# A change to a kernel

A Trainium2 kernel in Tile. Each change is traced through the code before it is run; then its result is given, and at the end why.

## The inputs

From the reference program:

~~~python
D_MODEL = 2048
BATCH = 1
SEQ = 256
DEPTH = 1
CHUNK = 64
N_MEM = 256
HG_WIDTH = D_MODEL // 2
HG_KDIM = 128
HG_HEADS = HG_WIDTH // HG_KDIM
HG_VDIM = HG_WIDTH // HG_HEADS
LRU_WIDTH = D_MODEL // 2
LRU_BLOCKS = 8
LRU_BLOCK = LRU_WIDTH // LRU_BLOCKS
CONV_WIDTH = 4
LRU_C = 8.0
XA_HEADS = 4
XA_HEAD_DIM = D_MODEL // XA_HEADS
D_FF = 256 * ((8 * D_MODEL // 3 + 255) // 256)
N_BRANCH = 2
IN_COLS = 4 * HG_WIDTH + 2 * LRU_WIDTH + N_BRANCH * D_MODEL
EPS = 1e-6
kernel_name = 'hybrid_hgrn2_rglru_gated_merge_macaron'
~~~

The reference program's inputs, by name, type and shape:

~~~text
x: float32 [1, 256, 2048]
mem: float32 [1, 256, 2048]
ffn1_norm: float32 [1, 2048]
ffn1_w_up: float32 [1, 2048, 11264]
ffn1_w_down: float32 [1, 5632, 2048]
mix_norm: float32 [1, 2048]
w_in: float32 [1, 2048, 10240]
b_gate: float32 [1, 2, 2048]
hgrn_lb_logits: float32 [2, 1024]
hgrn_norm: float32 [1, 1024]
conv_w: float32 [1, 4, 1024]
conv_b: float32 [1, 1024]
lru_wa: float32 [1, 8, 128, 128]
lru_ba: float32 [1, 1024]
lru_wx: float32 [1, 8, 128, 128]
lru_bx: float32 [1, 1024]
lru_lambda: float32 [1, 1024]
w_branch_a: float32 [1, 1024, 2048]
w_branch_b: float32 [1, 1024, 2048]
w_out: float32 [1, 2048, 2048]
xattn_norm: float32 [1, 2048]
mem_norm: float32 [1, 2048]
xattn_wq: float32 [1, 2048, 2048]
xattn_wkv: float32 [1, 2048, 4096]
xattn_wo: float32 [1, 2048, 2048]
ffn2_norm: float32 [1, 2048]
ffn2_w_up: float32 [1, 2048, 11264]
ffn2_w_down: float32 [1, 5632, 2048]
final_norm: float32 [2048]
~~~

## The kernel

This version passes the check below. Parts that the changes do not touch are left out, as marked.

~~~python
from contextlib import ExitStack, contextmanager
from itertools import count
import concourse.bass as bass
import concourse.tile as tile
from concourse import mybir
from concourse._compat import with_exitstack
F32 = mybir.dt.float32
F32R = mybir.dt.float32r
ACT = mybir.ActivationFunctionType
ALU = mybir.AluOpType
P = 128
T = 256
D = 2048
KT = D // P
DFF = 5632
FT = DFF // P
NG = DFF // 512
EPS = 1e-6
HEADS = 4
HD = D // HEADS
LEVELS = [1, 2, 4, 8, 16, 32, 64]
BACC = {"dynamic_dma_scratch_size": 1024}
VEC = {}
_at = 0
for _name, _n in [
    ("ffn1_norm", 16), ("mix_norm", 16), ("xattn_norm", 16), ("mem_norm", 16),
    ("ffn2_norm", 16), ("hgrn_norm", 8), ("lb0", 8), ("lb1", 8), ("lam", 8), ("conv_w", 32),
    ("conv_b", 8), ("ba", 8), ("bx", 8),
    ("ident", P), ("masks", 32 + 16 * 5),
]:
    VEC[_name] = (_at, _n)
    _at += _n
NVEC = _at
PAD = 16
def ffn_order():
    out, down = [("plain", 0, p) for p in range(8)], [("down", 0, 1, c, 0) for c in range(4)]
    for g in range(1, NG):
        if g < 3:
            out += [(("mixed", "fast")[p % 2], g, p) for p in (0, 1, 2, 3, 5, 4, 7, 6)]
        else:
            out += [("mixed" if p in (0, 6) else "fast", g, p) for p in (1, 3, 0, 4, 2, 6, 5, 7)]
        if g > 2 and g % 2:
            down = [("down", g - 2, 2, c, b) for c in range(4) for b in (g - 2, g - 1)]
        n = 2 if g < 3 else 4
        out, down = out + down[:n], down[n:]
    return out + [("down", NG - 2, 2, c, b) for c in range(4) for b in (NG - 2, NG - 1)]
@with_exitstack
def block_kernel(ctx: ExitStack, tc: tile.TileContext, xT, xin, memT, vec, gfin, bgate, lruw, wu1, wd1, win, wv,
                 wg, wab, wout, wq, wk, wvm, wo, wu2, wd2, out_):
    nc = tc.nc
    pe, dve, act, sp = nc.tensor, nc.vector, nc.scalar, nc.sync
    def pool(name, bufs, **kw):
        return ctx.enter_context(tc.tile_pool(name=name, bufs=bufs, **kw))
    const = pool("const", 1)
    rawp = pool("raw", 3)
    hp = pool("h", 3)
    lp = pool("l", 3)
    slots = pool("slots", 24)
    small = pool("small", 2)
    psum = pool("psum", 8, space=bass.MemoryType.PSUM)
    scoped = {}
    @contextmanager
    def scope(**pools):
        with ExitStack() as inner:
            for name, bufs in pools.items():
                scoped[name] = inner.enter_context(tc.tile_pool(name=name, bufs=bufs, reuse_waits="tile"))
            yield
            scoped.clear()
    def slot(dt=F32, name="slot"):
        return slots.tile([P, 1024], dt, name=name, tag="slot")
    def t1(name="t1"):
        return scoped["tmp"].tile([P, T], F32, name=name, tag="t1")
    def bank(name="acc"):
        return psum.tile([P, 512], F32, name=name, tag="acc")
    vt = const.tile([P, NVEC], F32, name="vt")
    small_n = VEC["ident"][0]
    act.dma_start(vt[:, :small_n], vec[:, :small_n])
    def col(name, i=0, n=1):
        a = VEC[name][0] + i
        return vt[:, a:a + n]
    ones = const.tile([P, P], F32, name="ones")
    dve.memset(ones, 1.0)
    warm = bank("warm")
    for _ in range(16):
        pe.matmul(warm[:, :P], ones, ones, start=True, stop=True)
    eps = const.tile([P, 1], F32, name="eps")
    act.activation(eps, ones[:, :1], ACT.Copy, scale=EPS)
    xt = [const.tile([P, 4 * T], F32, name=f"x{q}") for q in range(4)]
    x = [xt[k // 4][:, (k % 4) * T:(k % 4 + 1) * T] for k in range(KT)]
    ident = col("ident", 0, P)
    done = {}
    def split(h, l, raw):
        done["high"] = act.activation(h, raw, ACT.Copy).ins
        done["low"] = dve.tensor_tensor(out=l, in0=raw, in1=h.bitcast(F32), op=ALU.subtract).ins
    def split_tiles():
        return hp.tile([P, 2048], F32R, name="h", tag="h"), lp.tile([P, 2048], F32R, name="l", tag="l")
    plan, ahead = [], []
    orders = dict.fromkeys(("ffn1", "ffn2"), ffn_order())
    def plan_ffn(name, wu, wd):
        for e in orders[name]:
            src = wd[e[4], e[3]] if e[0] == "down" else wu[e[1], e[2]]
            kind = "fast" if e[0] == "fast" else "added" if e[0] == "mixed" and e[1] > 2 else "plain"
            plan.append(((name,) + e, src, kind))
    def plan_columns(name, w, which):
        plan.extend(((name, i), w[i], "plain") for i in which)
    def plan_rows(name, w, g):
        plan.extend(((name, g, kq), w[g, kq], "plain") for kq in range(w.shape[1]))
    plan_ffn("ffn1", wu1, wd1)
    for hf in range(2):
        for base in (8, 0):
            plan_columns("in", win, range(base + hf * 4, base + hf * 4 + 4))
        plan_rows("v", wv, hf)
        plan_columns("in", win, range(16 + hf * 4, 20 + hf * 4))
    for hf in range(2):
        for base in (24, 32):
            plan_columns("in", win, range(base + hf * 4, base + hf * 4 + 4))
    for name, w, n in (("gate", wg, 8), ("ab", wab, 8), ("out", wout, 4)):
        for g in range(n):
            plan_rows(name, w, g)
    plan_columns("q", wq, range(KT))
    plan_columns("k", wk, range(KT))
    for name, w in (("mv", wvm), ("o", wo)):
        for g in range(4):
            plan_rows(name, w, g)
    plan_ffn("ffn2", wu2, wd2)
    head, rest = [], {}
    planned = count()
    in_turn = ExitStack()
    def weights(*key):
        while plan and len(ahead) < 2:
            i = next(planned)
            k, src, kind = plan.pop(0)
            if i == 0:
                in_turn.enter_context(tc.manual_schedule(engines={sp.engine, act.engine, dve.engine}))
            if i < len(head):
                head[i]()
            if plan and plan[0][2] == "added":
                begun.append(begin_added(plan[0][1]))
            ahead.append((k, prepare(src, kind, 4 if i < 4 else 1)))
            if i in rest:
                rest[i]()
            if i == 7:
                in_turn.close()
        k, w = ahead.pop(0)
        assert k == key, (k, key)
        return w
    begun = []
    def begin_added(src):
        raw = rawp.tile([P, 2048], F32, name="raw", tag="raw")
        l = lp.tile([P, 2048], F32R, name="l", tag="l")
        sp.dma_start(raw, src)
        act.activation(l, raw, ACT.Copy, scale=-1.0)
        nc.gpsimd.dma_start(l, raw, accum_op=ALU.add)
        return raw, l
    def prepare(src, kind, cuts=1):
        if kind == "added":
            raw, l = begun.pop(0)
            h = hp.tile([P, 2048], F32R, name="h", tag="h")
            done["high"] = act.activation(h, raw, ACT.Copy).ins
            return h, l
        raw = rawp.tile([P, 2048], F32, name="raw", tag="raw")
        n = 2048 // cuts
        if kind == "plain":
            h, l = split_tiles()
            for a in range(0, 2048, n):
                sp.dma_start(raw[:, a:a + n], src[:, a:a + n])
                split(h[:, a:a + n], l[:, a:a + n], raw[:, a:a + n])
            return h, l
        sp.dma_start(raw, src)
        td = scoped["wide"].tile([P, 2048], F32, name="td", tag="wide")
        two = [v[:, a:a + 1024].rearrange("p (i n) -> p i n", i=2) for v, a in ((td, 0), (raw, 512))]
        dve.tensor_tensor(out=two[0], in0=raw[:, None, :512].broadcast_to([P, 2, 512]), in1=two[1], op=ALU.subtract)
        dve.tensor_tensor(out=td[:, 1024:1536], in0=raw[:, 1024:1536], in1=td[:, :512], op=ALU.subtract)
        dve.tensor_tensor(out=td[:, 1536:], in0=raw[:, 1536:], in1=td[:, 1024:1536], op=ALU.subtract)
        h, l = split_tiles()
        split(h[:, 512:], l[:, 512:], raw[:, 512:])
        th = hp.tile([P, 2048], F32R, name="h", tag="h")
        tl = scoped["wide"].tile([P, 2048], F32R, name="tl", tag="wide")
        for a in (0, 1024):
            split(th[:, a:a + 1024], tl[:, a:a + 1024], td[:, a:a + 1024])
        return (h, l), (th, tl)
    def product(xs, w, late=()):
        acc = bank()
        h, l = w
        def high(ks):
            for k in ks:
                pe.matmul(acc, h[:, k * P:(k + 1) * P], xs[k], start=k == 0, stop=False)
        def low(ks):
            for k in ks:
                done["product"] = pe.matmul(acc[:, :T], l[:, k * P:(k + 1) * P], xs[k][:, :T], start=False,
                                            stop=k == KT - 1).ins
        high(range(KT - 4))
        was_late = bool(late)
        if was_late:
            flush(late)
            low(range(KT - 4))
        high(range(KT - 4, KT))
        low(range(KT - 4 if was_late else 0, KT))
        return acc
    def rows_product(accs, xs, w, k0, first, last):
        terms = [(xs[k0 + j], t, j) for j in range(4) for t in range(2)]
        h, l = ([v[:, j * 512:(j + 1) * 512] for j in range(4)] for v in w)
        for x, t, j in terms:
            pe.matmul(accs[t], x[:, t * P:][:, :P], h[j], start=first and j == 0, stop=False)
            pe.matmul(accs[t], x[:, T + t * P:][:, :P], h[j], start=False, stop=False)
        for x, t, j in terms:
            done["product"] = pe.matmul(accs[t], x[:, t * P:][:, :P], l[j], start=False, stop=last and j == 3).ins
    def flush(late):
        while late:
            late.pop(0)()
    def summed(acc, out=None, by=None):
        lo = t1("lo")
        act.activation(lo, acc[:, T:], ACT.Copy)
        out = t1("sum") if out is None else out
        dve.tensor_tensor(out=out, in0=acc[:, :T], in1=lo, op=ALU.add)
        if by is not None:
            dve.tensor_tensor(out=out, in0=out, in1=by, op=ALU.mult)
        return out
    class Operands:
        def __init__(self):
            self.tiles = []
            self.cur = None
        def new(self):
            if len(self.tiles) % 2 == 0:
                self.cur = slot(F32R, "ops")
            t = self.cur[:, (len(self.tiles) % 2) * 512:][:, :512]
            self.tiles.append(t)
            return t
        def add(self, src, gain=None):
            t = self.new()
            if gain is None:
                act.activation(t[:, :T], src, ACT.Copy)
                dve.tensor_tensor(out=t[:, T:], in0=src, in1=t[:, :T].bitcast(F32), op=ALU.subtract)
            else:
                act.activation(t[:, :T], src, ACT.Copy, scale=gain)
                dve.scalar_tensor_tensor(out=t[:, T:], in0=src, scalar=gain, in1=t[:, :T].bitcast(F32),
                                         op0=ALU.mult, op1=ALU.subtract)
            return t
        def add_two(self, acc):
            a = self.new()
            self.new()
            ov = self.cur.rearrange("p (z s c) -> p z s c", z=2, s=2)
            av = acc.rearrange("p (z c) -> p z c", z=2)
            act.activation(ov[:, :, 0], av, ACT.Copy)
            dve.tensor_tensor(out=ov[:, :, 1], in0=av, in1=ov[:, :, 0].bitcast(F32), op=ALU.subtract)
    class Squares:
        def __init__(self):
            self.ss = None
        def add(self, src):
            if self.ss is None:
                self.ss = small.tile([P, T], F32, name="ss", tag="ss")
                act.activation(self.ss, src, ACT.Square)
            else:
                s = t1("sq")
                act.activation(s, src, ACT.Square)
                dve.tensor_tensor(out=self.ss, in0=self.ss, in1=s, op=ALU.add)
        def rstd(self):
            acc = bank()
            pe.matmul(acc[:, :T], ones, self.ss, start=True, stop=True)
            std = t1("std")
            act.activation(std, acc[:, :T], ACT.Sqrt, bias=eps, scale=1.0 / D)
            r = small.tile([P, T], F32, name="rstd", tag="rstd", bufs=3)
            dve.reciprocal(out=r, in_=std)
            return r
        def rstd_tokens(self):
            acc = bank()
            for t in range(2):
                pe.matmul(acc[:, t:t + 1], self.ss[:, t * P:(t + 1) * P], ones[:, :1], start=True, stop=True)
            std = small.tile([P, 2], F32, name="stdt", tag="stdt")
            act.activation(std, acc[:, :2], ACT.Sqrt, bias=eps, scale=1.0 / D)
            r = small.tile([P, 2], F32, name="rtok", tag="rtok")
            dve.reciprocal(out=r, in_=std)
            return r
    FFN_POOLS = dict(wide=3, hd=1)
    class TokenSquares:
        def __init__(self):
            self.ss = small.tile([P, 8 + PAD], F32, name="sst", tag="sst")[:, :8]
        def add(self, c, ts=range(2)):
            for t in ts:
                name = "hd" if "hd" in scoped else "tmp2"
                junk = scoped[name].tile([P, 512], F32, name="junk", tag=name)
                act.activation(junk, xt[c][:, t * 512:(t + 1) * 512], ACT.Square,
                               accum_out=self.ss[:, t * 4 + c:t * 4 + c + 1])
        def rstd_tokens(self, ts=range(2)):
            std = small.tile([P, 2], F32, name="stdt", tag="stdt")
            r = small.tile([P, 2], F32, name="rtok", tag="rtok")
            a, n = ts[0], len(ts)
            s, q = std[:, a:a + n], r[:, a:a + n]
            dve.tensor_reduce(out=s, in_=self.ss[:, 4 * a:4 * (a + n)].rearrange("p (t c) -> p t c", t=n),
                              axis=mybir.AxisListType.X, op=ALU.add)
            act.activation(s, s, ACT.Sqrt, bias=eps, scale=1.0 / D)
            dve.reciprocal(out=q, in_=s)
            return r
    def root_ready(x):
        root = small.tile([P, 1], F32, name="root", tag="root")
        act.activation(root, x[:, :1], ACT.Abs)
        act.activation(root, root, ACT.Sqrt)
    def by_feature(r):
        diag = t1("diag")
        for t in range(2):
            dve.tensor_scalar(out=diag[:, t * P:(t + 1) * P], in0=ident, scalar1=r[:, t:t + 1], scalar2=None,
                              op0=ALU.mult)
        acc = bank()
        pe.matmul(acc[:, :T], ones, diag, start=True, stop=True)
        o = small.tile([P, T], F32, name="rstd", tag="rstd", bufs=3)
        act.activation(o, acc[:, :T], ACT.Copy)
        return o
    def turned(tile, n=2):
        accs = [bank(), bank()]
        for m in range(4):
            for t in range(2):
                pe.transpose(accs[m // 2][:, m % 2 * T + t * P:][:, :P], tile[:, t * 512 + m * P:][:, :P], ident)
        return accs
    def normed(ops, c, gain):
        accs = turned(xt[c])
        for m in range(4):
            ops.add(accs[m // 2][:, m % 2 * T:][:, :T], col(gain, 4 * c + m))
    BOTH = [2, 4]
    xd = []
    def operand_pairs(src, gain, q, xg, out):
        for a in src:
            i = len(out)
            g = xg[:, i * 512:(i + 1) * 512]
            for z in range(2):
                act.activation(g[:, z * T:][:, :T], a[:, z * T:(z + 1) * T], ACT.Copy,
                               scale=col(gain, 4 * q + 2 * i + z))
            h, l = slot(F32R, "xh"), slot(F32R, "xl")
            split(h[:, :512], l[:, :512], g)
            less = None if i else (h[:, 512:768], l[:, 512:768])
            if 2 * q + i in BOTH:
                if 2 * q + i == BOTH[0]:
                    xd.append(slot(F32R, "xd"))
                n = 512 * BOTH.index(2 * q + i)
                less = [xd[-1][:, a:a + 256] for a in (n, n + 256)]
            out.append(((h, l), less))
        def sums(which=((0, "less"), (0, "sums"), (1, "less"), (1, "sums"))):
            s = slot(name="xs")
            for i, ((h, l), less) in enumerate(out):
                a = [xg[:, i * 512 + j * P:][:, :P] for j in range(4)]
                def made(h, l, n, at, terms):
                    o = [s[:, at + j * P:][:, :P] for j in range(n)]
                    for j, (x, y, op) in enumerate(terms(o)):
                        dve.tensor_tensor(out=o[j], in0=x, in1=y, op=op)
                    split(h, l, s[:, at:at + n * P])
                if less and (i, "less") in which:
                    made(*less, 2, 0, lambda o: ((a[0], a[1], ALU.subtract), (a[2], a[3], ALU.subtract)))
                if (i or 2 * q in BOTH) and (i, "sums") in which:
                    if not i and len(which) > 1:
                        s = slot(name="xs")
                    made(h[:, 512:], l[:, 512:], 4, 512 * i,
                         lambda o: ((a[1], a[3], ALU.add), (o[0], a[0], ALU.subtract),
                                    (a[1], a[0], ALU.subtract), (a[2], o[1], ALU.subtract)))
        return sums
    def three(products):
        for acc, (ah, al), (bh, bl), start, _ in products:
            pe.matmul(acc, ah, bh, start=start, stop=False)
            pe.matmul(acc, al, bh, start=False, stop=False)
        for acc, (ah, al), (bh, bl), _, stop in products:
            pe.matmul(acc, ah, bl, start=False, stop=stop)
    def part(pair, i, n):
        return [v[:, i * n:(i + 1) * n] for v in pair]
    PRODUCTS = {
        "fast": [(0, 1, 0), (2, 3, 1), (7, 2, 2), (4, 4, 3), (6, 5, 4), (5, 6, 5), (3, 7, 6)],
        "mixed": [(0, 1, 1), (2, 3, 1), (1, 1, 6), (3, 3, 6), (1, 0, 3), (3, 2, 3), (-1, 0, 2), (-2, 2, 2)],
        "plain": [(0, 0, 1), (1, 0, 2), (0, 1, 0), (1, 1, 3), (2, 2, 1), (3, 2, 2), (2, 3, 0), (3, 3, 3)],
    }
    def ffn(name, pairs, sq, then, begin=(), sums=()):
        order = orders[name]
        uses = {}
        for e in order:
            if e[0] != "down":
                for i, (_, _, n) in enumerate(PRODUCTS[e[0]]):
                    uses.setdefault((e[1], n), []).append((e[2], i))
        hids, accs = {}, {}
        late = []
        rstd = None
        def activate(sg, gate, up, t):
            act.activation(sg, gate, ACT.Silu, scale=rstd[:, t:t + 1])
            dve.scalar_tensor_tensor(out=sg, in0=up, scalar=rstd[:, t:t + 1], in1=sg, op0=ALU.mult, op1=ALU.mult)
        def turn(g, hid):
            for y in range(2):
                acc = bank()
                for z in range(2):
                    for t in range(2):
                        pe.transpose(acc[:, z * T + t * P:][:, :P], hid[t][:, (2 * y + z) * P:][:, :P], ident)
                o = slot(F32R, "hidop")
                ov = o.rearrange("p (z s c) -> p z s c", z=2, s=2)
                av = acc.rearrange("p (z c) -> p z c", z=2)
                act.activation(ov[:, :, 0], av, ACT.Copy)
                dve.tensor_tensor(out=ov[:, :, 1], in0=av, in1=ov[:, :, 0].bitcast(F32), op=ALU.subtract)
                hids[2 * g + y] = o
        def tick():
            for i in range(len(late)):
                n, f = late.pop(0)
                if n > 1:
                    late.append((n - 1, f))
                else:
                    f()
        for at, e in enumerate(order):
            w = weights(name, *e)
            kind = e[0]
            following = order[at + 1][0] if at + 1 < len(order) else None
            if kind != "down":
                g, p = e[1:]
                fast = kind == "fast"
                products = []
                for i, (a, b, n) in enumerate(PRODUCTS[kind]):
                    u = uses[g, n]
                    if u[0] == (p, i):
                        accs[n] = bank()
                    own, less = pairs[p]
                    products.append((accs[n], part(own, a, P) if a >= 0 else part(less, -1 - a, P), part(w[b // 4] if fast else w, b % 4, 512),
                                     u[0] == (p, i), u[-1] == (p, i)))
                three(products)
                last = at + 1 == len(order) or order[at + 1][1] != g or following == "down"
                ends = kind != "plain" and uses[g, 0][-1][0] == p
                if ends or last:
                    if ends or kind == "plain":
                        ev = scoped["wide"].tile([P, 2048], F32, name="ev", tag="wide")
                        e0, e1, e2, e3 = (ev[:, i * 512:(i + 1) * 512] for i in range(4))
                        if rstd is None:
                            with tc.issue_after(done["high"]):
                                rstd = sq.rstd_tokens()
                if ends:
                    act.activation(e0, accs[0], ACT.Copy)
                    dve.tensor_tensor(out=e1, in0=accs[5], in1=e0, op=ALU.add)
                    dve.tensor_tensor(out=e2, in0=accs[4], in1=e1, op=ALU.add)
                if last:
                    if kind == "plain":
                        activate(e0, accs[0], accs[1], 0)
                        activate(e3, accs[3], accs[2], 1)
                    else:
                        for o, n, x in ((e0, 1, e0), (e1, 3, e1), (e1, 2, e1)):
                            dve.tensor_tensor(out=o, in0=accs[n], in1=x, op=ALU.add)
                        activate(e0, e0, e1, 0)
                        for o, n, x in ((e3, 6, e2), (e2, 3, e2)):
                            dve.tensor_tensor(out=o, in0=accs[n], in1=x, op=ALU.add)
                        activate(e3, e3, e2, 1)
                    late.append((4 if g else 2, lambda g=g, hid=(e0, e3): turn(g, hid)))
            else:
                first, n, c, block = e[1:]
                if block == first:
                    accs["down"] = [bank(), bank()]
                for t in range(2):
                    products = []
                    for k in range(4):
                        a = hids[2 * block + k // 2][:, k % 2 * 512:][:, :512]
                        products.append((accs["down"][t], (a[:, t * P:][:, :P], a[:, T + t * P:][:, :P]),
                                         part(w, k, 512), block == first and k == 0, block == first + n - 1 and k == 3))
                    three(products)
                    if block == first + n - 1:
                        o = xt[c][:, t * 512:(t + 1) * 512]
                        done["residual"] = dve.scalar_tensor_tensor(out=o, in0=accs["down"][t], scalar=0.5, in1=o,
                                                                    op0=ALU.mult, op1=ALU.add).ins
                        if block == NG - 1:
                            then(c, t)
            if sums and not begin:
                sums.pop(0)()
            flush(begin)
            tick()
    pairs1, sq1 = [], TokenSquares()
    xq, sums1 = {}, []
    def head_x(p):
        q = p // 2
        if p % 2 == 0:
            xq[q] = slot(name="xf"), slot(name="xg"), []
        src, xg, out = xq[q]
        a = p % 2 * 512
        sp.dma_start(src[:, a:a + 512], xT[:, p * 512:(p + 1) * 512])
        sums = operand_pairs([src[:, a:a + 512]], "ffn1_norm", q, xg, out)
        if p % 2:
            sums1.append(sums)
        pairs1.append(out[-1])
    def head_residual(i):
        for c in (2 * i, 2 * i + 1):
            for t in range(2):
                sp.dma_start(xt[c][:, t * 512:(t + 1) * 512], xin[t * P:(t + 1) * P, c * 512:(c + 1) * 512])
            sq1.add(c)
        if i:
            sp.dma_start(vt[:, small_n:NVEC], vec[:, small_n:])
    head += [lambda p=p: head_x(p) for p in range(8)]
    for i in range(2):
        rest[4 + i] = lambda i=i: head_residual(i)
    for q, i in enumerate((3, 7, 8, 9)):
        rest[i] = lambda q=q: sums1[q](((0, "less"), (1, "sums")))
    def late_sums(q):
        with tc.issue_after(done["low"]):
            sums1[q](((0, "sums"),))
    for q, i in ((1, 16), (2, 17)):
        rest[i] = lambda q=q: late_sums(q)
    par = const.tile([P, 96], F32, name="par")
    lb, oml, c8, nc8 = (par[:, i * 8:(i + 1) * 8] for i in range(4))
    w = [par[:, 32 + i * 8:40 + i * 8] for i in range(8)]
    def parameters():
        l0, l1, lam = col("lb0", 0, 8), col("lb1", 0, 8), col("lam", 0, 8)
        dve.tensor_tensor(out=w[0], in0=l0, in1=l1, op=ALU.max)
        dve.tensor_tensor(out=w[1], in0=l0, in1=w[0], op=ALU.subtract)
        dve.tensor_tensor(out=w[2], in0=l1, in1=w[0], op=ALU.subtract)
        act.activation(w[1], w[1], ACT.Exp)
        act.activation(w[2], w[2], ACT.Exp)
        dve.tensor_tensor(out=w[2], in0=w[1], in1=w[2], op=ALU.add)
        dve.reciprocal(out=w[2], in_=w[2])
        dve.tensor_tensor(out=lb, in0=w[1], in1=w[2], op=ALU.mult)
        dve.tensor_scalar(out=oml, in0=lb, scalar1=-1.0, scalar2=1.0, op0=ALU.mult, op1=ALU.add)
        act.activation(w[3], lam, ACT.Abs)
        act.activation(w[3], w[3], ACT.Exp, scale=-1.0)
        dve.tensor_scalar(out=w[4], in0=w[3], scalar1=2.0, scalar2=None, op0=ALU.add)
        dve.reciprocal(out=w[4], in_=w[4])
        dve.tensor_tensor(out=w[4], in0=w[3], in1=w[4], op=ALU.mult)
        dve.tensor_tensor(out=w[5], in0=w[4], in1=w[4], op=ALU.mult)
        dve.tensor_scalar(out=w[6], in0=w[5], scalar1=1.0 / 19, scalar2=None, op0=ALU.mult)
        for k in range(8, 0, -1):
            dve.scalar_tensor_tensor(out=w[6], in0=w[6], scalar=1.0 / (2 * k + 1), in1=w[5],
                                     op0=ALU.add, op1=ALU.mult)
        dve.scalar_tensor_tensor(out=w[6], in0=w[6], scalar=1.0, in1=w[4], op0=ALU.add, op1=ALU.mult)
        dve.tensor_scalar(out=w[7], in0=lam, scalar1=0.0, scalar2=None, op0=ALU.min)
        dve.scalar_tensor_tensor(out=w[7], in0=w[6], scalar=-2.0, in1=w[7], op0=ALU.mult, op1=ALU.add)
        dve.tensor_scalar(out=c8, in0=w[7], scalar1=8.0, scalar2=None, op0=ALU.mult)
        dve.tensor_scalar(out=nc8, in0=w[7], scalar1=-8.0, scalar2=None, op0=ALU.mult)
    xs2, sq2 = Operands(), TokenSquares()
    late2 = []
    def to_mix(c, t):
        sq2.add(c, [t])
        if t == 0:
            return
        if c == 0:
            with tc.issue_after(done["residual"]):
                parameters()
        if c == 2:
            root_ready(xt[c])
        if c < 3:
            normed(xs2, c, "mix_norm")
        else:
            late2.append(lambda: normed(xs2, c, "mix_norm"))
    with scope(**FFN_POOLS):
        ffn("ffn1", pairs1, sq1, to_mix)
    middle = ExitStack()
    middle.enter_context(scope(tmp=8, tmp2=2, scores=1, extra=2))
    xs = xs2.tiles
    side = []
    def pump(n):
        while n > 0 and side:
            try:
                with tc.issue_after(done["product"]):
                    n -= n if next(side[0]) else 1
            except StopIteration:
                side.pop(0)
    def heads(t):
        return t.rearrange("p (h t) -> p h t", h=4)
    Q, F, G, XB, GB = ({} for _ in range(5))
    v = [scoped["extra"].tile([P, 1024], F32, name=f"v{t}", tag="extra") for t in range(2)]
    rs = {}
    def proj(i):
        acc = product(xs, weights("in", i), late2)
        if not rs:
            rs["t"] = sq2.rstd_tokens()
            rs["f"] = by_feature(rs["t"])
        return acc
    def unit_silu(to, base, i):
        hf, h = divmod(i, 4)
        if h == 0:
            to[hf] = slot(name="silu")
        s = summed(proj(base + i), by=rs["f"])
        o = heads(to[hf])[:, h]
        act.activation(o, s, ACT.Sigmoid)
        dve.tensor_tensor(out=o, in0=o, in1=s, op=ALU.mult)
    def unit_f(i):
        hf, h = divmod(i, 4)
        if h == 0:
            F[hf] = slot(name="f")
        s = summed(proj(8 + i), by=rs["f"])
        o = heads(F[hf])[:, h]
        act.activation(s, s, ACT.Sigmoid)
        dve.tensor_scalar(out=o, in0=s, scalar1=oml[:, i:i + 1], scalar2=lb[:, i:i + 1], op0=ALU.mult, op1=ALU.add)
    def unit_plain(to, base, i):
        hf, h = divmod(i, 4)
        if h == 0:
            to[hf] = slot(name="plain")
        summed(proj(base + i), out=heads(to[hf])[:, h], by=rs["f"])
    vacc = {}
    def unit_v(g, kq):
        if kq == 0:
            vacc[g] = [bank(), bank()]
        rows_product(vacc[g], xs, weights("v", g, kq), 4 * kq, kq == 0, kq == 3)
        if kq == 3:
            for t in range(2):
                act.activation(v[t][:, g * 512:(g + 1) * 512], vacc[g][t], ACT.Copy, scale=rs["t"][:, t:t + 1])
    gates = {}
    def unit_gate(g, kq):
        if kq == 0:
            vacc["gate", g] = [bank(), bank()]
            if g % 2 == 0:
                vacc["bias"] = slot(name="bgate")
                sp.dma_start(vacc["bias"], bgate[:, g * 512:(g + 2) * 512])
        accs = vacc["gate", g]
        rows_product(accs, xs, weights("gate", g, kq), 4 * kq, kq == 0, kq == 3)
        if kq == 3:
            o = gates[g] = slot(name="gate")
# ... lines 599 to 602 left out
    Y = {}
    S = scoped["scores"].tile([P, 3 * 512], F32, name="S", tag="S")
    dve.memset(S[:, :1024], 0.0)
    def hgrn(hf):
# ... lines 607 to 613 left out
        def within(n, out):
            acc, wide = bank(), 16 if n else 32
            for i in range(8):
                for b in range(4):
# ... lines 618 to 621 left out
                    pe.matmul(acc[b * 32:(b + 1) * 32, i * wide:(i + 1) * wide], kv[:, i % 4, at:at + 32], r,
                              start=True, stop=True)
            m = col("masks", 32 + 16 * (n.bit_length() - 1), 16) if n else col("masks", 0, 32)
            dve.tensor_tensor(out=out.rearrange("p (i t) -> p i t", i=8),
                              in0=acc[:, :8 * wide].rearrange("p (i t) -> p i t", i=8),
# ... lines 627 to 632 left out
        tot, at = f, 0
        for n in LEVELS:
            if n >= 32:
# ... lines 636 to 643 left out
                for a in range(0, P, 2 * n):
                    act.activation(S[a:a + n, :1024].rearrange("p (i t) -> p i t", t=P)[:, :, a + n:a + 2 * n],
                                   acc[a:a + n, :8 * n].rearrange("p (i n) -> p i n", n=n), ACT.Copy)
                yield
            else:
                part = t1("part")[:, :P]
                within(n, part)
# ... lines 651 to 653 left out
                if n == 16:
                    for a in range(0, P, 32):
                        act.activation(S[a:a + 32, :1024].rearrange("p (i t) -> p i t", t=P)[:, :, a:a + 32],
                                       own[a:a + 32].rearrange("p (i t) -> p i t", t=32), ACT.Copy)
                yield
            pairs = tot.rearrange("p (j two) -> p j two", two=2)
# ... lines 660 to 668 left out
        acc = bank()
        for h in range(4):
            pe.matmul(acc[:, h * P:(h + 1) * P], kv[:, h, :P], qv[:, h, P:], start=True, stop=True)
        act.activation(S[:, 1024:], acc, ACT.Copy)
        yield True
        y = Y["a", hf] = slot(name="ya")
        for pair in range(2):
# ... lines 676 to 690 left out
            std = scoped["tmp2"].tile([P, 512], F32, name="ostd", tag="part")
            act.activation(std, ss, ACT.Sqrt, bias=eps, scale=1.0 / P)
            yield
            for z in range(2):
# ... lines 695 to 702 left out
    def lru(hf):
# ... lines 704 to 707 left out
        for n in range(4):
            b = hf * 4 + n
            o = heads(xc)[:, n]
            act.activation(o, xb[:, n], ACT.Identity, bias=col("conv_b", b), scale=col("conv_w", b))
            for j in range(1, 4):
                dve.scalar_tensor_tensor(out=o[:, j:], in0=xb[:, n, :T - j], scalar=col("conv_w", j * 8 + b),
# ... lines 714 to 723 left out
        for n in range(4):
            b = hf * 4 + n
            act.activation(heads(a)[:, n], heads(r)[:, n], ACT.Exp, scale=c8[:, b:b + 1])
            act.activation(heads(r)[:, n], heads(r)[:, n], ACT.Tanh, scale=nc8[:, b:b + 1])
        m = slot(name="m")
        act.activation(m, a, ACT.Square)
# ... lines 730 to 746 left out
    for hf in range(2):
# ... lines 748 to 750 left out
        units += [lambda i=i: unit_silu(G, 16, i) for i in range(hf * 4, hf * 4 + 4)]
        units += [lambda hf=hf: side.append(hgrn(hf)) or True]
    for hf in range(2):
        units += [lambda i=i: unit_plain(XB, 24, i) for i in range(hf * 4, hf * 4 + 4)]
        units += [lambda i=i: unit_plain(GB, 32, i) for i in range(hf * 4, hf * 4 + 4)]
        units += [lambda hf=hf: side.append(lru(hf)) or True]
    for g in range(8):
        if g == 6:
            units += [lambda: side.append(branch_a()) or True]
        units += [lambda g=g, kq=kq: unit_gate(g, kq) for kq in range(4)]
    ys = Operands()
    def branch_a():
        for h in range(8):
            ys.add(heads(Y["a", h // 4])[:, h % 4])
            yield
    for u in units:
        if not u():
            pump(2)
    pump(1 << 30)
# ... lines 770 to 773 left out
    def merge(c, accs):
        m = slot(name="merge")
        for t in range(2):
            o = m[:, t * 512:(t + 1) * 512]
            g = [gates[2 * c + b][:, t * 512:(t + 1) * 512] for b in range(2)]
            dve.tensor_tensor(out=o, in0=accs[0][t], in1=g[0], op=ALU.mult)
            dve.tensor_tensor(out=g[1], in0=accs[1][t], in1=g[1], op=ALU.mult)
            dve.tensor_tensor(out=o, in0=o, in1=g[1], op=ALU.add)
        def turn():
            for acc in turned(m):
                merged.add_two(acc)
        late.append(turn)
# ... lines 786 to 794 left out
    def to_residual(c, accs):
        for t in range(2):
            o = xt[c][:, t * 512:(t + 1) * 512]
            dve.tensor_tensor(out=o, in0=accs[t], in1=o, op=ALU.add)
# ... lines 799 to 811 left out
    for m in range(KT):
        acc = product(xs3.tiles, weights("q", m), late)
# ... lines 814 to 816 left out
        qs.add(summed(acc, by=rstd))
        for i in range(2 * m, 2 * m + 2) if m < 4 else (m + 4,) if m < 12 else ():
            if i % 4 == 0:
                mt = slot(name="mem")
# ... lines 821 to 826 left out
        acc = product(ms.tiles, weights("k", m))
        if m == 0:
            rmem, rmtok = sqm.rstd(), sqm.rstd_tokens()
        ks.add(summed(acc, by=rmem))
    probs = {}
    def scores(h):
        p = slot(name="p")
        pv = p.rearrange("p (t m) -> p t m", t=4)
        for t in range(2):
# ... lines 836 to 842 left out
            st = small.tile([P, 4], F32, name="st", tag="st", bufs=4)
# ... lines 844 to 849 left out
        acc = bank()
# ... lines 851 to 855 left out
        av = acc.rearrange("p (m t) -> p m t", m=2)
        act.activation(psv[:, :, :T], av, ACT.Copy)
        dve.tensor_tensor(out=psv[:, :, T:], in0=av, in1=psv[:, :, :T].bitcast(F32), op=ALU.subtract)
        probs[h] = ps
# ... lines 860 to 862 left out
    for g in range(4):
# ... lines 864 to 867 left out
        for t in range(2):
            s = slot(F32R, "vs")
            f = scoped["tmp2"].tile([P, 512], F32, name="vf", tag="part")
            act.activation(f, accs[t], ACT.Copy, scale=rmtok[:, t:t + 1])
            act.activation(s[:, :512], f, ACT.Copy)
            dve.tensor_tensor(out=s[:, 512:], in0=f, in1=s[:, :512].bitcast(F32), op=ALU.subtract)
            vs[g, t] = s
# ... lines 875 to 886 left out
    def to_ffn(c):
        out = []
        sums2.append(operand_pairs(turned(xt[c]), "ffn2_norm", c, slot(name="xg"), out))
        pairs2.extend(out)
        if c < 2:
            sums2.pop(0)()
# ... lines 893 to 903 left out
    def to_out(c, t):
# ... lines 905 to 910 left out
        if c < 3:
            dve.tensor_tensor(out=y[c], in0=y[c], in1=g, op=ALU.mult)
        if c == 2 and t:
            root_ready(y[c])
        if c == 3:
            r = sq5.rstd_tokens([t])[:, t:t + 1]
            dve.scalar_tensor_tensor(out=y[3], in0=y[3], scalar=r, in1=g, op0=ALU.mult, op1=ALU.mult)
            act.activation(y[0], y[0], ACT.Copy, scale=r)
            dve.tensor_scalar(out=y[2], in0=y[2], scalar1=r, scalar2=None, op0=ALU.mult)
            act.activation(y[1], y[1], ACT.Copy, scale=r)
            for i, q in ((3, sp), (0, act), (2, sp), (1, act)):
                q.dma_start(out_[t * P:(t + 1) * P, i * 512:(i + 1) * 512], y[i])
    with scope(**FFN_POOLS):
        ffn("ffn2", pairs2, sq4, to_out, late, sums2)
def _layout(inputs):
    import numpy as np
    a = {k: np.asarray(v) for k, v in inputs.items()}
    def columns(w):
        k, m = w.shape
        return np.ascontiguousarray(w.reshape(k // P, P, m // P, P).transpose(2, 1, 0, 3)).reshape(m // P, P, k)
    def rows(w):
        m = w.shape[1]
        w = w.reshape(-1, 4, P, m // 512, 512).transpose(3, 0, 2, 1, 4)
        return np.ascontiguousarray(w).reshape(m // 512, -1, P, 2048)
    def up(w):
        w = w.reshape(8, 2, P, 2, NG, 512)[:, :, :, ::-1]
        return np.ascontiguousarray(w.transpose(4, 0, 2, 1, 3, 5)).reshape(NG, 8, P, 2048)
    def down(w):
        w = w.reshape(NG, 4, P, 4, 512)
        return np.ascontiguousarray(w.transpose(0, 3, 2, 1, 4)).reshape(NG, 4, P, 2048)
    def by_turns(u, v):
        return np.ascontiguousarray(np.stack([t.reshape(-1, 4, 512) for t in (u, v)], axis=2)).reshape(-1, 2 * D)
    def features(t):
        return np.ascontiguousarray(t[0].T.reshape(KT, P, T).transpose(1, 0, 2)).reshape(P, KT * T)
    def vector(t):
        return t.reshape(-1, P).T
    vec = np.zeros((P, NVEC), np.float32)
    def put(name, t):
        at, n = VEC[name]
        vec[:, at:at + n] = t
# ... lines 951 to 969 left out
    return {
# ... lines 971 to 973 left out
        "lruw": np.ascontiguousarray(lruw).reshape(P, 16 * P),
        "wu1": up(a["ffn1_w_up"][0]), "wd1": down(a["ffn1_w_down"][0]),
        "win": win, "wv": rows(w[:, 2048:3072]), "wg": wg, "wab": wab, "wout": rows(a["w_out"][0]),
        "wq": columns(a["xattn_wq"][0]), "wk": columns(wkv[:, :D]), "wvm": rows(wkv[:, D:]),
        "wo": rows(a["xattn_wo"][0]),
        "wu2": up(a["ffn2_w_up"][0]), "wd2": down(a["ffn2_w_down"][0]),
    }
def kernel(**inputs):
# ... lines 982 to 986 left out
    args = [
        nc.dram_tensor(n, t.shape, mybir.dt.from_np(t.dtype), kind="ExternalInput").ap() for n, t in arrays.items()
    ]
    args.append(nc.dram_tensor("out", (T, D), F32, kind="ExternalOutput").ap())
# ... lines 991 to 994 left out
def unlayout(o):
    return o.reshape(1, T, D)
~~~

## The check

Each version is built for the chip and then run in the instruction-level simulator with its race detector on. The run must end, and the outputs must be finite and agree with the reference within bounds. A version can fail by a data race, a semaphore race, a deadlock, NaN or inf, wrong values, a read of memory that it has not written, or a refusal by the build. The simulator fills memory that was never written with NaN and refuses most reads of bytes that still belong to an earlier tile. Tile gives a tile its slot at its first write; tiles of one tag take their slots in the order in which the code first writes them, while other ready work may be reordered; a deadlock over slots is found when the kernel is built.

## Change 1, to the kernel above

~~~diff
--- before.py
+++ after.py
@@ -55,7 +55,7 @@
     rawp = pool("raw", 3)
     hp = pool("h", 3)
     lp = pool("l", 3)
-    slots = pool("slots", 24)
+    slots = pool("slots", 21)
     small = pool("small", 2)
     psum = pool("psum", 8, space=bass.MemoryType.PSUM)
     scoped = {}
~~~

### Trace

1. One hunk: `slots = pool("slots", 24)` becomes `pool("slots", 21)`. It touches the SBUF tag "slot", `[P, 1024]` F32 or F32R tiles of 4 KiB per partition, reached through `slot()`. No shape, semaphore, PSUM bank or index changes, and SBUF use falls by 12 KiB per partition, so no space sum is needed.

2. Slots held through ffn1 by the operands. `operand_pairs` runs for p = 0..7, and each call takes `h, l = slot(F32R, "xh"), slot(F32R, "xl")`: 8 × 2 = 16. `xd.append(slot(F32R, "xd"))` runs only when `2 * q + i == BOTH[0]`, that is q=1, i=0. The value 4 (q=2, i=0) reuses `xd[-1]`, so 1 more. The total is 17. `pairs[p]` is read by every group g = 0..10, so none of the 17 is released before group 10. That leaves 4 free slots now and 7 before.

3. The head: do `xf` and `xg` fit? `xf` goes once its pair is split. `xg` goes when its last sums are made. Only q=1 and q=2 satisfy `2 * q in BOTH`, so only their `xg` must wait for `late_sums`. At the last head piece the count is 17 operands, plus `xg` of q=1, 2, 3 and a passing `xf` or `xs`: at most 21 when q=0 has been finished at `rest[3]`. The start of the kernel may therefore still get through.

4. `late_sums` at i = 16 and 17. The order has group 0 at indices 0 to 7, group 1 at 8 to 15, downs at 16 and 17, group 2 at 18 to 25, downs at 26 and 27. `weights` prepares one ahead, so `rest[16]` is traced at index 15. `turn(0)` was queued with count 2 at index 7 and fires at index 8, taking 2 `hidop` slots. At index 15 the holders are 17 + `xg` of q=1 and q=2 + 2 = 21. `s = slot(name="xs")` is the 22nd. With 24 slots it fits.

5. Who could release one for that `xs`? `xg` of q=1 is read by this very sums call, whose results go to `s`, and `xg` of q=2 by the next. Block 0's `hidop` slots are read by the four downs of group 0, the last at index 27. The operands last until group 10. So the only possible source is index 27.

6. Can index 27 be reached without that slot? `turn(1)` is queued at index 15 with count 4 and fires at index 18. Its transposes take two `bank()` tiles, and its `hidop` tiles come after `xs` in the tag's order, so its copies cannot start and both banks stay held. Group 2 then needs accumulators n = 0..6, seven banks, with six left of the eight. The downs at 26 and 27 take their banks after these.

7. Could reordered products free a bank in group 2? The first mixed element uses n 1, 6, 3, 2, and the next, fast, opens the others. The blocked accumulator's products keep their weight tiles from `hp`, which has 3 buffers. A fast element needs two of them (`h` and `th`), and each later fast element has a product for the same accumulator. The group's weights therefore run out before `ends`, where `accs[0]` would first be drained. The cycle is slot, down, bank, copy, slot.

8. A second, independent count in steady state. For g=3, `down` is rebuilt as c = 0..3 over blocks 1 and 2, four emitted after group 3 and four after group 4. `turn(3)` is queued with count 4 and fires at the third of those downs. Blocks 1 and 2 hold 4 slots and are both still read by c = 2, 3 after group 4: 17 + 4 = 21, all taken. `turn(3)` wants two more, 23 in all. 24 covers it; 21 does not.

9. That blockage too is followed to its end. `turn(3)` holds two banks; group 4 opens with p=1, "fast", whose seven products each open a bank, with six available. The downs that would release block 1 come after. Elements p=1, 3, 0 each retain an `hp` buffer for the product of the blocked accumulator, so all three buffers are used and no accumulator finishes.

10. Could this end as a stale read instead? A tile gets its slot only after the earlier tile's release, so nothing is overwritten early. Lines left out (`_layout`, `hgrn`, `lru`) belong to setup or later phases and do not enter this count.

11. Ranking: the group 2 shortage is met first, and the group 3 shortage does not depend on how `late_sums` is scheduled. Both demand more than 21 live slots, and the wait cannot be resolved by later work. The forecast is a deadlock over slots, found when the kernel is built.

Verdict before the run: it deadlocks (chance of passing: 4 in 100).

### Result

The version deadlocked.

~~~text
DeadlockException: Deadlock detected!
Tile xs_816 (needed by I-817, InstTensorTensor from kernel.py::343) is waiting for a slot of tag 'slot' of pool 'slots' (bufs=21); all of that tag's slots are held by hidop_594, hidop_602, xd_197, xg_189, xg_295, xh_119, xh_141, xh_193, xh_240, xh_299, xh_348, xh_400, xh_437, xl_120, xl_142, xl_194, xl_241, xl_300, xl_349, xl_401, xl_438.
Tile acc_999 (needed by I-1010, InstMatmult from kernel.py::356) is waiting for a slot of tag 'acc' (without tag= or offset=, a tile's tag is its name) of pool 'psum' (bufs=8); all of that tag's slots are held by acc_947, acc_948, acc_949, acc_950, acc_975, acc_983, acc_997, acc_998.
Tile tl_1072 (needed by I-1074, InstTensorTensor from kernel.py::94) is waiting for a slot of tag 'wide' of pool 'wide' (bufs=3); all of that tag's slots are held by td_1063, tl_1032, tl_942.
Tile h_1099 (needed by I-1102, InstActivation from kernel.py::93) is waiting for a slot of tag 'h' (without tag= or offset=, a tile's tag is its name) of pool 'h' (bufs=3); all of that tag's slots are held by h_1031, h_1071, h_941.
Tile raw_1196 (needed by I-1199, InstDMACopy from kernel.py::166) is waiting for a slot of tag 'raw' (without tag= or offset=, a tile's tag is its name) of pool 'raw' (bufs=3); all of that tag's slots are held by raw_1098, raw_1125, raw_1165.
If the tiles on a line above must be live at the same time, raise bufs= for their tag or give some of them another tag.
  line 991, in kernel: with tile.TileContext(nc) as tc:
~~~

## Why change 1 failed

Another version passed the same check. Against the failing version (the hunks that bear on the fault; 9 others are left out):

~~~diff
--- before.py
+++ after.py
@@ -55,7 +56,7 @@
     rawp = pool("raw", 3)
     hp = pool("h", 3)
     lp = pool("l", 3)
-    slots = pool("slots", 21)
+    slots = pool("slots", 24)
     small = pool("small", 2)
     psum = pool("psum", 8, space=bass.MemoryType.PSUM)
     scoped = {}
~~~

The `slots` pool with 21 buffers causes it. By group 2 of ffn1 the lasting holders are 8 `xh`, 8 `xl` and 1 `xd`, 17 in all. Two `xg` tiles stay for `late_sums`, and two `hidop` tiles stay for block 0's four downs. That is 17 + 2 + 2 = 21, the message's list exactly.

`xs_816`, likely the `s = slot(name="xs")` of the first `late_sums`, is the 22nd. It and the second `late_sums` must run before the `xg` tiles go. The `xh` and `xl` tiles last to group 10, `xd` lasts to the p=4 element late in group 2, and block 0 lasts until its fourth down, after group 2.

The next `turn` then cannot get its `hidop` slots, as these are first written after `xs`. Likely it keeps two banks, `acc_975` and `acc_983`. The first mixed element of group 2 holds four (`acc_947` to `acc_950`), and the fast element gets two (`acc_997`, `acc_998`) and waits for `acc_999`. The weights of this and the next fast elements then hold the `h` and `wide` buffers, so neither the p=4 element that would free `xd` nor the downs that would free block 0 are reached.

The code decides the counts; the rule that a tile waits for a released slot of its tag is in the message. The repair is `slots = pool("slots", 24)`: 22 tiles fit, so it removes the wait and does not just silence the check.

On a chip. The build stops while the instructions are being ordered, so no program exists and nothing reaches a chip.

The trace in hindsight. Step 4 decided it, with steps 5 to 7 closing the cycle: 17 + 2 + 2 = 21 and `xs` as the 22nd, just as the message lists. Step 2 is false about `xd`: only the mixed elements p=2 and p=4 read it, and these are mixed in groups 1 and 2 alone, so it goes after index 23 and not in group 10. Step 5 is therefore false in naming index 27 as the only source, but index 23 is not reached either, because its weights wait for an `h` buffer. The result confirms step 6's shortage of banks, and step 7's end of the `h` buffers; the message adds that `wide` also ran out, with `td_1063`, `tl_1032` and `tl_942` holding it. Steps 8 and 9 name a second shortage, 17 + 4 + 2 = 23 slots against 21, but `xd` is gone by then, so the count is 16 + 4 + 2 = 22. The first `hidop` of `turn(3)` would get a slot and free its bank, which leaves seven banks for group 4, so the blockage of step 9, and step 11's second deadlock, do not follow. The build stops earlier, so this is not run. The passing version, which again has 24, passed. Step 10 sets the left-out lines aside, and the holders named in the message bear that out.

To carry over. When a change lowers `bufs` of a shared tag, count the tiles live at each deferred allocation, here that of `late_sums`, and follow who could free one before that point.
